# Finish stage: the PSUM turn order, the split of modulation between ScalarE and VectorE, and the order of SyncE stores

A Trainium2 kernel in raw Bass, reviewed for correctness before it was run.

## The reference

~~~python
import jax, jax.numpy as jnp
from jax import lax
import numpy as np
D_MODEL = 1024
BATCH = 1
SEQ = 128
DEPTH = 2
DEC_BATCH = 1
DEC_SEQ = 256
PAST_LEN = 128
GRID_W = 64
HEAD_DIM = 64
ATT_DIM = D_MODEL // 2
RWKV_DIM = D_MODEL // 4
CONV_DIM = D_MODEL // 4
MIX_DIM = ATT_DIM + RWKV_DIM + CONV_DIM
ATT_HEADS = ATT_DIM // HEAD_DIM
ATT_KV_HEADS = 2
ATT_GROUP = ATT_HEADS // ATT_KV_HEADS
KV_DIM = ATT_KV_HEADS * HEAD_DIM
WINDOW = 128
ATT_BLOCK = 128
ROPE_THETA = 10000.0
RWKV_HEADS = RWKV_DIM // HEAD_DIM
W_RANK = 32
A_RANK = 32
G_RANK = 64
RWKV_LNX_EPS = 64e-5
CONV_WIDTH = 3
CONV_GROUPS = CONV_DIM // HEAD_DIM
PEER_HEADS = 8
PEER_NKEYS = 128
PEER_EXPERTS = PEER_NKEYS * PEER_NKEYS
PEER_TOPK = 16
PEER_DKEY = 256
PEER_HALF = PEER_DKEY // 2
PEER_CHUNK = 128
LN_EPS = 1e-5
ALPHA = (2 * DEPTH) ** 0.25
BETA = (8 * DEPTH) ** -0.25
NEG = -1e30
IN_WIDTHS = (ATT_DIM, KV_DIM, KV_DIM,
             RWKV_DIM, RWKV_DIM, RWKV_DIM, 2 * W_RANK, 2 * A_RANK, G_RANK,
             CONV_DIM, CONV_DIM, CONV_DIM)
IN_TOTAL = sum(IN_WIDTHS)
SPLIT_POINTS = tuple(int(s) for s in np.cumsum(IN_WIDTHS)[:-1])
kernel_name = 'hybrid_diffusion_rwkv7_conv_swa_peer_step'
def layer_norm(x, g, b, eps=LN_EPS):
    xf = x.astype(jnp.float32)
    mu = jnp.mean(xf, axis=-1, keepdims=True)
    var = jnp.mean(jnp.square(xf - mu), axis=-1, keepdims=True)
    return ((xf - mu) * lax.rsqrt(var + eps)).astype(x.dtype) * g + b
def _rope_axis(x, pos):
    half = x.shape[-1] // 2
    freqs = ROPE_THETA ** (-jnp.arange(half, dtype=jnp.float32) / half)
    ang = pos.astype(jnp.float32)[:, None] * freqs[None, :]
    cos = jnp.cos(ang)[None, :, None, :]
    sin = jnp.sin(ang)[None, :, None, :]
    x1, x2 = x[..., :half], x[..., half:]
    return jnp.concatenate([x1 * cos - x2 * sin, x1 * sin + x2 * cos], axis=-1).astype(x.dtype)
def rope_2d(x):
    n = x.shape[1]
    rows = n // GRID_W
    t = jnp.arange(rows * GRID_W)
    row, col = t // GRID_W, t % GRID_W
    ax = x.shape[-1] // 2
    return jnp.concatenate([_rope_axis(x[..., :ax], row), _rope_axis(x[..., ax:], col)], axis=-1)
def context_attention(q, k, v, sink):
    b, c = q.shape[:2]
    qg = q.reshape(b, c, ATT_KV_HEADS, ATT_GROUP, HEAD_DIM)
    s = jnp.einsum('bqhgd,bkhd->bhgqk', qg, k).astype(jnp.float32) * (HEAD_DIM ** -0.5)
    sink_l = jnp.broadcast_to(sink.astype(jnp.float32).reshape(1, ATT_KV_HEADS, ATT_GROUP, 1, 1), s.shape[:-1] + (1,))
    p = jax.nn.softmax(jnp.concatenate([sink_l, s], axis=-1), axis=-1)[..., 1:].astype(v.dtype)
    out = jnp.einsum('bhgqk,bkhd->bqhgd', p, v)
    return out.reshape(b, c, ATT_DIM)
def window_attention(q, k, v, ck, cv, sink):
    b, s = q.shape[:2]
    nb = s // ATT_BLOCK
    c = ck.shape[1]
    qb = q.reshape(b, nb, ATT_BLOCK, ATT_KV_HEADS, ATT_GROUP, HEAD_DIM)
    def band(t):
        tb = t.reshape(b, nb, ATT_BLOCK, ATT_KV_HEADS, HEAD_DIM)
        tp = jnp.pad(tb, ((0, 0), (1, 1), (0, 0), (0, 0), (0, 0)))
        return jnp.concatenate([tp[:, :-2], tp[:, 1:-1], tp[:, 2:]], axis=2)
    kw, vw = band(k), band(v)
    scale = HEAD_DIM ** -0.5
    s_win = jnp.einsum('bnqhgd,bnkhd->bnhgqk', qb, kw).astype(jnp.float32) * scale
    s_ctx = jnp.einsum('bnqhgd,bchd->bnhgqc', qb, ck).astype(jnp.float32) * scale
    qi = jnp.arange(ATT_BLOCK)[:, None]
    kj = jnp.arange(3 * ATT_BLOCK)[None, :]
    rel = kj - ATT_BLOCK - qi
    kpos = (jnp.arange(nb)[:, None, None] - 1) * ATT_BLOCK + kj[None]
    mask = (jnp.abs(rel) <= WINDOW)[None] & (kpos >= 0) & (kpos < s)
    s_win = jnp.where(mask[None, :, None, None], s_win, NEG)
    sink_l = jnp.broadcast_to(sink.astype(jnp.float32).reshape(1, 1, ATT_KV_HEADS, ATT_GROUP, 1, 1), s_ctx.shape[:-1] + (1,))
    p = jax.nn.softmax(jnp.concatenate([sink_l, s_ctx, s_win], axis=-1), axis=-1).astype(v.dtype)
    p_ctx, p_win = p[..., 1:1 + c], p[..., 1 + c:]
    out = jnp.einsum('bnhgqc,bchd->bnqhgd', p_ctx, cv) + jnp.einsum('bnhgqk,bnkhd->bnqhgd', p_win, vw)
    return out.reshape(b, s, ATT_DIM)
def rwkv_scan(r, w, k, v, a, b, s0, reverse):
    xs = tuple(jnp.moveaxis(z.astype(jnp.float32), 1, 0) for z in (r, w, k, v, a, b))
    def step(s, inp):
        r_t, w_t, k_t, v_t, a_t, b_t = inp
        sa = jnp.einsum('bhij,bhj->bhi', s, a_t)
        s = s * w_t[:, :, None, :] + sa[..., None] * b_t[:, :, None, :] + v_t[..., None] * k_t[:, :, None, :]
        return s, jnp.einsum('bhij,bhj->bhi', s, r_t)
    s_fin, ys = lax.scan(step, s0.astype(jnp.float32), xs, reverse=reverse)
    return jnp.moveaxis(ys, 0, 1), s_fin
def rwkv_time_mix(r, k, v, w_down, a_down, g_down, s0, w0, w_up, a0, a_up, g_up, k_k, k_a, r_k, lnx_g, lnx_b):
    bsz, t = r.shape[:2]
    def heads(z):
        return z.reshape(bsz, t, RWKV_HEADS, HEAD_DIM)
    kk = heads(k * k_k).astype(jnp.float32)
    kk = kk * lax.rsqrt(jnp.maximum(jnp.sum(kk * kk, axis=-1, keepdims=True), 1e-24))
    rh, vh = heads(r), heads(v)
    rk_h = r_k.reshape(RWKV_HEADS, HEAD_DIM)
    ys, bonus, finals = [], [], []
    for d in range(2):
        w_log = -jax.nn.softplus(-(w0[d] + jnp.tanh(w_down[..., d * W_RANK:(d + 1) * W_RANK]) @ w_up[d])) - 0.5
        w = jnp.exp(-jnp.exp(w_log.astype(jnp.float32)))
        a = jax.nn.sigmoid(a0[d] + a_down[..., d * A_RANK:(d + 1) * A_RANK] @ a_up[d])
        kd = heads(k * (1.0 + (a - 1.0) * k_a))
        y, s_fin = rwkv_scan(rh, heads(w), kd, vh, -kk, kk * heads(a).astype(jnp.float32), s0[:, d], reverse=(d == 1))
        ys.append(y)
        finals.append(s_fin)
        bonus.append(jnp.sum(rh * kd * rk_h, axis=-1, keepdims=True) * vh)
    y = ys[0] + ys[1]
    mu = jnp.mean(y, axis=-1, keepdims=True)
    var = jnp.mean(jnp.square(y - mu), axis=-1, keepdims=True)
    yn = ((y - mu) * lax.rsqrt(var + RWKV_LNX_EPS)).reshape(bsz, t, RWKV_DIM).astype(r.dtype) * lnx_g + lnx_b
    g = jax.nn.sigmoid(g_down) @ g_up
    out = (yn + (bonus[0] + bonus[1]).reshape(bsz, t, RWKV_DIM)) * g
    return out, jnp.stack(finals, axis=1).astype(r.dtype)
def short_conv(bg, cg, u, w):
    z = cg * u
    zp = jnp.pad(z, ((0, 0), (1, 1), (0, 0)))
    y = w[0] * zp[:, :-2] + w[1] * zp[:, 1:-1] + w[2] * zp[:, 2:]
    return bg * y
def peer_ffn(h, wq, subkeys, u_tab, v_tab):
    b, s, d = h.shape
    xc = h.reshape(-1, PEER_CHUNK, d)
    def chunk(xt):
        q = (xt @ wq).reshape(PEER_CHUNK, PEER_HEADS, 2, PEER_HALF)
        sc = jnp.einsum('thpd,hpnd->thpn', q, subkeys).astype(jnp.float32)
        s_top, i_top = lax.top_k(sc, PEER_TOPK)
        cand = (s_top[:, :, 0, :, None] + s_top[:, :, 1, None, :]).reshape(PEER_CHUNK, PEER_HEADS, PEER_TOPK * PEER_TOPK)
        cidx = (i_top[:, :, 0, :, None] * PEER_NKEYS + i_top[:, :, 1, None, :]).reshape(PEER_CHUNK, PEER_HEADS, PEER_TOPK * PEER_TOPK)
        f_s, f_i = lax.top_k(cand, PEER_TOPK)
        e = jnp.take_along_axis(cidx, f_i, axis=-1)
        g = jax.nn.softmax(f_s, axis=-1).astype(xt.dtype)
        act = jax.nn.gelu(jnp.einsum('thkd,td->thk', u_tab[e], xt))
        return jnp.einsum('thk,thkd->td', g * act, v_tab[e])
    return lax.map(chunk, xc).reshape(b, s, d)
def trunk_layer(x, mod, ctx, w_in, w_out, sink, rw_w0, rw_w_up, rw_a0, rw_a_up, rw_g_up, rw_kk, rw_ka, rw_rk,
                rw_lnx_g, rw_lnx_b, conv_w, ln1_g, ln1_b, ln2_g, ln2_b, peer_wq, peer_subkeys, peer_u, peer_v):
    sh1, sc1, g1, sh2, sc2, g2 = jnp.split(mod, 6, axis=-1)
    b, s = x.shape[:2]
    h = x * (1.0 + sc1) + sh1
    p = h @ w_in
    aq, ak, av, rr, rk, rv, wd, ad, gd, cb, cc, cu = jnp.split(p, SPLIT_POINTS, axis=-1)
    aq = aq.reshape(b, s, ATT_HEADS, HEAD_DIM)
    ak = ak.reshape(b, s, ATT_KV_HEADS, HEAD_DIM)
    av = av.reshape(b, s, ATT_KV_HEADS, HEAD_DIM)
    if ctx is None:
        att = context_attention(aq, ak, av, sink)
        s0 = jnp.zeros((b, 2, RWKV_HEADS, HEAD_DIM, HEAD_DIM), jnp.float32)
    else:
        ck, cv, s0 = ctx
        att = window_attention(rope_2d(aq), rope_2d(ak), av, ck, cv, sink)
    rw, s_fin = rwkv_time_mix(rr, rk, rv, wd, ad, gd, s0, rw_w0, rw_w_up, rw_a0, rw_a_up, rw_g_up,
                              rw_kk, rw_ka, rw_rk, rw_lnx_g, rw_lnx_b)
    cvo = short_conv(cb, cc, cu, conv_w)
    mix = jnp.concatenate([att, rw, cvo], axis=-1) @ w_out
    x = layer_norm(ALPHA * x + g1 * mix, ln1_g, ln1_b)
    h = x * (1.0 + sc2) + sh2
    x = layer_norm(ALPHA * x + g2 * peer_ffn(h, peer_wq, peer_subkeys, peer_u, peer_v), ln2_g, ln2_b)
    if ctx is None:
        return x, (ak, av, s_fin)
    return x, None
def setup_inputs(seed: int = 0) -> dict:
    key = jax.random.key(seed)
    ks = jax.random.split(key, 40)
    f32 = jnp.float32
    D = D_MODEL
    def nrm(i, shape, scale=1.0):
        return scale * jax.random.normal(ks[i], shape, f32)
    return {
        'x_prompt': nrm(0, (BATCH, SEQ, D)),
        'x_sample': nrm(1, (DEC_BATCH, DEC_SEQ, D)),
        'cache_k': nrm(2, (DEC_BATCH, DEPTH, PAST_LEN, ATT_KV_HEADS, HEAD_DIM)),
        'cache_v': nrm(3, (DEC_BATCH, DEPTH, PAST_LEN, ATT_KV_HEADS, HEAD_DIM)),
        'state_rwkv': nrm(4, (DEC_BATCH, DEPTH, 2, RWKV_HEADS, HEAD_DIM, HEAD_DIM), 0.3),
        'c': nrm(5, (DEC_BATCH, D)),
        'c_ctx': nrm(6, (D,)),
        'ln_in_g': 1.0 + nrm(7, (D,), 0.02),
        'ln_in_b': nrm(8, (D,), 0.02),
        'w_ada': nrm(9, (DEPTH, D, 6 * D), 0.5 * D ** -0.5),
        'b_ada': nrm(10, (DEPTH, 6 * D), 0.02),
        'w_in': nrm(11, (DEPTH, D, IN_TOTAL), D ** -0.5),
        'w_out': nrm(12, (DEPTH, MIX_DIM, D), BETA * MIX_DIM ** -0.5),
        'att_sink': nrm(13, (DEPTH, ATT_HEADS), 0.5),
        'rw_w0': jax.random.uniform(ks[14], (DEPTH, 2, RWKV_DIM), f32, -6.0, 0.0),
        'rw_w_up': nrm(15, (DEPTH, 2, W_RANK, RWKV_DIM), 0.1),
        'rw_a0': nrm(16, (DEPTH, 2, RWKV_DIM), 0.5),
        'rw_a_up': nrm(17, (DEPTH, 2, A_RANK, RWKV_DIM), 0.5 * A_RANK ** -0.5),
        'rw_g_up': nrm(18, (DEPTH, G_RANK, RWKV_DIM), G_RANK ** -0.5),
        'rw_kk': 0.85 + nrm(19, (DEPTH, RWKV_DIM), 0.1),
        'rw_ka': 1.0 + nrm(20, (DEPTH, RWKV_DIM), 0.1),
        'rw_rk': nrm(21, (DEPTH, RWKV_DIM), 0.1),
        'rw_lnx_g': 1.0 + nrm(22, (DEPTH, RWKV_DIM), 0.02),
        'rw_lnx_b': nrm(23, (DEPTH, RWKV_DIM), 0.02),
        'conv_w': nrm(24, (DEPTH, CONV_WIDTH, CONV_DIM), CONV_WIDTH ** -0.5),
        'ln1_g': 1.0 + nrm(25, (DEPTH, D), 0.02),
        'ln1_b': nrm(26, (DEPTH, D), 0.02),
        'ln2_g': 1.0 + nrm(27, (DEPTH, D), 0.02),
        'ln2_b': nrm(28, (DEPTH, D), 0.02),
        'peer_wq': nrm(29, (DEPTH, D, PEER_HEADS * PEER_DKEY), D ** -0.5),
        'peer_subkeys': nrm(30, (DEPTH, PEER_HEADS, 2, PEER_NKEYS, PEER_HALF), PEER_HALF ** -0.5),
        'peer_u': nrm(31, (DEPTH, PEER_EXPERTS, D), D ** -0.5),
        'peer_v': nrm(32, (DEPTH, PEER_EXPERTS, D), BETA),
    }
def reference(x_prompt, x_sample, cache_k, cache_v, state_rwkv, c, c_ctx, ln_in_g, ln_in_b, w_ada, b_ada,
              w_in, w_out, att_sink, rw_w0, rw_w_up, rw_a0, rw_a_up, rw_g_up, rw_kk, rw_ka, rw_rk,
              rw_lnx_g, rw_lnx_b, conv_w, ln1_g, ln1_b, ln2_g, ln2_b, peer_wq, peer_subkeys, peer_u, peer_v):
    xp = layer_norm(x_prompt, ln_in_g, ln_in_b)
    xs = layer_norm(x_sample, ln_in_g, ln_in_b)
    ks, vs, sts = [], [], []
    for l in range(DEPTH):
        mod_ctx = (jax.nn.silu(c_ctx) @ w_ada[l] + b_ada[l])[None, None, :]
        mod_lat = (jax.nn.silu(c) @ w_ada[l] + b_ada[l])[:, None, :]
        wl = (w_in[l], w_out[l], att_sink[l], rw_w0[l], rw_w_up[l], rw_a0[l], rw_a_up[l], rw_g_up[l],
              rw_kk[l], rw_ka[l], rw_rk[l], rw_lnx_g[l], rw_lnx_b[l], conv_w[l], ln1_g[l], ln1_b[l],
              ln2_g[l], ln2_b[l], peer_wq[l], peer_subkeys[l], peer_u[l], peer_v[l])
        xp, (k_l, v_l, s_l) = trunk_layer(xp, mod_ctx, None, *wl)
        ks.append(k_l)
        vs.append(v_l)
        sts.append(s_l)
        xs, _ = trunk_layer(xs, mod_lat, (cache_k[:, l], cache_v[:, l], state_rwkv[:, l]), *wl)
    new_k = jnp.stack(ks, axis=1)
    new_v = jnp.stack(vs, axis=1)
    new_s = jnp.stack(sts, axis=1)
    return (xp, xs, new_k, new_v, new_s)
_drawn_inputs = setup_inputs
def setup_inputs(seed=0):
    import zlib
    import numpy as np
    out = dict(_drawn_inputs(seed))
    spreads = {}
    factors = {'cache_k': 6.156,
     'cache_v': 5.569,
     'state_rwkv': 8.0,
     'att_sink': 41.878,
     'rw_lnx_g': 43.432,
     'rw_lnx_b': 44.083}
    for name, (base, spread) in spreads.items():
        noise = np.random.default_rng([zlib.crc32(name.encode()), seed]).standard_normal(out[name].shape)
        drawn = base * np.exp(spread * noise) if base else spread * noise
        out[name] = __import__('jax').numpy.asarray(drawn.astype(out[name].dtype))
    for name, factor in factors.items():
        out[name] = (out[name] * factor).astype(out[name].dtype)
    return out
~~~

## The kernel before

This version passed the check below.

Parts that the change does not touch are left out, as marked.

~~~python
import numpy as np
import concourse.bass as bass
from concourse import mybir
from concourse.alu_op_type import AluOpType as ALU
from contextlib import ExitStack
ACT = mybir.ActivationFunctionType
AX = mybir.AxisListType
F32, F32R, BF16, U32 = mybir.dt.float32, mybir.dt.float32r, mybir.dt.bfloat16, mybir.dt.uint32
P = 128
D = 1024
KD = D // P
DEPTH = 2
TILES = 3
TOK = TILES * P
SEQ_OF_TILE = (0, 1, 1)
HD = 64
RANK = 32
CHUNK = 64
N_LEVELS = 6
HEADS = 8
N_IN = 20
QB, KB, VB, RB, RKB, RVB, WAB, GB, CBB, CCB, CUB = 0, 4, 5, 6, 8, 10, 12, 13, 14, 16, 18
NEG = -1e30
LN_EPS, LNX_EPS = 1e-5, 64e-5
ALPHA = (2 * DEPTH) ** 0.25
TOPK = 16
NK = 128
PH = 8
JG = 32
JSTEP = TOK * 1 // JG
SLOTS = 4
PIECE = 2048
N_ADA, N_PIN, N_POUT, N_PQ, N_PEXP = 24, 10, 4, 8, 128
AT_IN = 0
AT_OUT = AT_IN + N_PIN
AT_Q = AT_OUT + N_POUT
AT_ADA = AT_Q + N_PQ
N_GATE2 = D // (PIECE // KD)
N_EARLY = N_ADA - N_GATE2
AT_EXP = AT_ADA + N_EARLY
NW_ADA = PIECE // KD
NEXT = DEPTH - 1
# ... lines 43 to 60 left out
def norm_steps(nc, dve, link, x, stats, mv, rstd, var_ready, std_ready, count, g, b, out):
# ... lines 62 to 64 left out
    link(nc.vector.bn_aggr(mv, stats))
    nc.vector.tensor_scalar(mv[:, 1:2], mv[:, 1:2], LN_EPS, None, ALU.add).then_inc(var_ready, 1)
    dve.wait_ge(std_ready, count)
    link(nc.vector.reciprocal(rstd, rstd))
# ... lines 69 to 77 left out
def make_core(nc, ctx, dram):
    c = Core()
    c.nc, c.dram = nc, dram
    sb = lambda name, shape, dt=F32: ctx.enter_context(nc.sbuf_tensor(name, shape, dt))
    sem = lambda name: ctx.enter_context(nc.semaphore(name))
# ... lines 83 to 89 left out
    c.x_dram = nc.dram_tensor("x_between_blocks", [TILES, P, D], F32, kind="Internal").ap()
    c.gate_dram = nc.dram_tensor("gate_rows", [DEPTH + 1, 2, 2, D], F32, kind="Internal").ap()
# ... lines 92 to 105 left out
def ada_product(c, s, pe, rows, piece_full, count, ring_slot, n, first=0):
# ... lines 107 to 114 left out
    ins.then_inc(s.full[b], 1)
def ada_copy(c, s, act, rows, n, first=0):
    b, r = s.steps.at("ada", n)
    act.wait_ge(s.full[b], r + 1)
# ... lines 119 to 130 left out
def ada_columns(c, s, dve):
# ... lines 132 to 134 left out
    c.nc.vector.tensor_copy(c.mod_cols[:, 0::2], cols[:, 0::2])
    c.nc.vector.tensor_scalar(c.mod_cols[:, 1::2], cols[:, 1::2], 1.0, None, ALU.add).then_inc(s.free[b], 1)
def store_gate(c, s, act, rows, which, place, stored):
    for n in range(N_GATE2):
        b, r = s.steps.at("ada", (8, N_EARLY)[which] + n)
        act.wait_ge(s.free[b], r + 1)
    act.dma_start(place, rows).then_inc(stored, 16)
def gate_place(c, l, which):
    return c.gate_dram[bass.ds(l, 1), which].rearrange("a s n -> (a s) n")
def begin(c):
    nc, dram = c.nc, c.dram
    with ExitStack() as ctx:
# ... lines 147 to 152 left out
        S = s.named
# ... lines 154 to 157 left out
        with nc.Block() as block:
# ... lines 159 to 171 left out
            def _(act):
# ... lines 173 to 179 left out
                for t in range(TILES):
                    act.wait_ge(S["var_ready"], t + 1)
                    nc.scalar.activation(rstd[:, t:t + 1], mv[:, t, 1:2], ACT.Sqrt).then_inc(S["std_ready"], 1)
                    ada_copy(c, s, act, rows, t)
                for n in range(TILES, N_ADA):
                    ada_copy(c, s, act, rows, n)
                for t in range(TILES):
                    act.wait_ge(S["normed"], t + 1)
                    act.dma_start(c.x_dram[t], x[:, t, :]).then_inc(S["stored"], 16)
                for which, q in enumerate((2, 5)):
                    store_gate(c, s, act, rows[:, q * D:(q + 1) * D], which, c.gate_dram[0, which], S["gates_stored"])
                b, r = s.steps.at("cols")
                act.wait_ge(s.free[b], r + 1)
                for t in range(TILES):
                    modulate(c, s, act, 0, t, 1)
                act.wait_ge(S["gates_stored"], 32)
                act.wait_ge(S["stored"], 16 * TILES)
            @block.vector
            def _(dve):
                link = in_order(dve, S["vdone"])
                nc.vector.memset(c.ones[:, :], 1.0)
                dve.wait_ge(S["exp_ready"], 1)
                link(nc.vector.tensor_scalar(cexp[:, :, :], cexp[:, :, :], 1.0, None, ALU.add))
                link(nc.vector.reciprocal(cexp[:, :, :], cexp[:, :, :]))
                nc.vector.tensor_tensor(c.silu[:, :, :], cond[:, :, :], cexp[:, :, :], ALU.mult).then_inc(S["cond_ready"], 1)
                dve.wait_ge(S["x_in"], 16 * TILES)
                dve.wait_ge(S["gb_in"], 16 * 3)
                for t in range(TILES):
                    norm_steps(nc, dve, link, x[:, t, :], stats[:, t, :], mv[:, t, :], rstd[:, t:t + 1], S["var_ready"],
                               S["std_ready"], t + 1, gb[:, 0, :], gb[:, 1, :], x[:, t, :]).then_inc(S["normed"], 1)
                ada_columns(c, s, dve)
                b, r = s.steps.at("cols")
                dve.wait_ge(s.free[b], r + 1)
                for t in range(TILES):
                    modulate(c, s, dve, 0, t, 0)
            @block.tensor
            def _(pe):
# ... lines 217 to 221 left out
                ada_transposes(c, s, pe, rows)
                pe.wait_ge(S["normed"], TILES)
                for t in range(TILES):
                    transpose_x(c, s, pe, x, t)
        clear(nc, s.sems)
class Stage:
    def __init__(self, c, ctx, name, turns, semaphores, banks=8):
        self.nc, self.ctx, self.name = c.nc, ctx, name
        self.steps = Turns(turns, banks)
        self.bank = [ctx.enter_context(c.nc.psum_tensor(f"{name}_bank{i}", [P, 512], F32)) for i in range(banks)]
        self.sems = []
# ... lines 233 to 235 left out
    def sem(self, name):
        self.sems.append(self.ctx.enter_context(self.nc.semaphore(f"{self.name}_{name}")))
        return self.sems[-1]
    def sb(self, name, shape, dt=F32):
        return self.ctx.enter_context(self.nc.sbuf_tensor(f"{self.name}_{name}", shape, dt))
def in_order(eng, done):
    count = [0]
    def link(ins):
        count[0] += 1
        ins.then_inc(done, 1)
        eng.wait_ge(done, count[0])
    return link
def project(c, l, pT, att, rw):
    nc, dram = c.nc, c.dram
    turns = [("proj", b) for b in range(N_IN)]
    with ExitStack() as ctx:
        s = Stage(c, ctx, "project", turns, ["w_high", "w_low", "h_high", "h_low"])
        at, bank, full, free, S = s.steps.at, s.bank, s.full, s.free, s.named
        hs = s.sb("hs", [P, 2, KD, TOK], F32R)
# ... lines 255 to 289 left out
PASSES = ((0, 0), (0, 1), (1, 0))
def split_high(c, s, act, first, m, ws, used=None):
    n = first + m
    act.wait_ge(c.ring_full[slot(n)], filled(n))
    if used is not None:
        b, r = used
        act.wait_ge(s.full[b], r + 1)
    c.nc.scalar.copy(ws[:, m % ws.shape[1], 0, :], c.ring[:, slot(n), :]).then_inc(s.named["w_high"], 1)
def split_low(c, s, dve, first, m, ws):
    dve.wait_ge(s.named["w_high"], m + 1)
    b = m % ws.shape[1]
    c.nc.vector.tensor_tensor(ws[:, b, 1, :], c.ring[:, slot(first + m), :], ws[:, b, 0, :].bitcast(F32),
                              ALU.subtract).then_inc(s.named["w_low"], 1)
def refill(c, s, sp, l, first, count):
    for m in range(count):
        sp.wait_ge(s.named["w_low"], m + 1)
        fill_slot(c, sp, l, first + m + SLOTS)
def split_rows_high(c, s, act, source, hs, tiles=range(TILES)):
    for t in tiles:
        cols = slice(t * P, (t + 1) * P)
        c.nc.scalar.copy(hs[:, 0, :, cols], source[:, :, cols]).then_inc(s.named["h_high"], 1)
def split_rows_low(c, s, dve, source, hs, tiles=range(TILES)):
    for t in tiles:
        dve.wait_ge(s.named["h_high"], t + 1)
        cols = slice(t * P, (t + 1) * P)
        c.nc.vector.tensor_tensor(hs[:, 1, :, cols], source[:, :, cols], hs[:, 0, :, cols].bitcast(F32),
                                  ALU.subtract).then_inc(s.named["h_low"], 1)
def weight_blocks_times_h(c, s, pe, n, turn, ws, hs):
    b, r = turn
    pe.wait_ge(s.named["w_low"], n // 2 + 1)
    pe.wait_ge(s.free[b], r)
    w = ws[:, (n // 2) % 2].rearrange("p s (h k n) -> p s h k n", h=2, k=KD)
    for k in range(KD):
        for i, (a, v) in enumerate(PASSES):
            ins = c.nc.tensor.matmul(s.bank[b][:, 0:TOK], w[:, a, n % 2, k, :], hs[:, v, k, :],
                                     start=(k == 0 and i == 0), stop=(k == KD - 1 and i == 2))
    ins.then_inc(s.full[b], 1)
def feature_turns(t):
    return [("xT", t, h) for h in range(2)]
def transpose_x(c, s, pe, x, t):
    for h in range(2):
        b, r = s.steps.at("xT", t, h)
        pe.wait_ge(s.free[b], r)
        for k in range(4):
            f = 4 * h + k
            ins = c.nc.tensor.transpose(s.bank[b][:, k * P:(k + 1) * P], x[:, t, f * P:(f + 1) * P], c.ident[:, :])
        ins.then_inc(s.full[b], 1)
def modulate(c, s, eng, q, t, h):
    b, r = s.steps.at("xT", t, h)
    eng.wait_ge(s.full[b], r + 1)
    for k in range(4):
        f, seq = 4 * h + k, SEQ_OF_TILE[t]
        out, block = c.hT[:, f, t * P:(t + 1) * P], s.bank[b][:, k * P:(k + 1) * P]
        shift, scale = (c.mod_cols[:, 2 * q + i, f, seq:seq + 1] for i in range(2))
        if h == 0:
            ins = c.nc.vector.tensor_scalar(out, block, scale, shift, ALU.mult, ALU.add)
        else:
            ins = c.nc.scalar.activation(out, block, ACT.Identity, bias=shift, scale=scale)
    ins.then_inc(s.free[b], 1)
class Tables:
    pass
def attention_tables(c, ctx):
    sb = lambda name, shape: ctx.enter_context(c.nc.sbuf_tensor("att_" + name, shape, F32))
    a = Tables()
    a.cosT, a.sinT, a.rotate = sb("cosT", [P, 2 * P]), sb("sinT", [P, 2 * P]), sb("rotate", [P, P])
    a.mask, a.sink, a.conv_w = sb("mask", [P, 2, 3 * P]), sb("sink", [P, HEADS]), sb("conv_w", [P, 2, 3])
    a.cacheT, a.vkey = sb("cacheT", [P, P]), sb("vkey", [P, 1 + TILES, P])
    return a
def load_attention_tables(c, eng, l, a):
    whole = lambda tensor: tensor[tuple(slice(None) for _ in tensor.shape)]
    for tensor, name in ((a.cosT, "cosT"), (a.sinT, "sinT"), (a.rotate, "rotate"), (a.mask, "att_mask")):
        eng.dma_start(whole(tensor), c.dram[name]).then_inc(c.att_tables_in, 16)
    for tensor, name in ((a.sink, "sink"), (a.conv_w, "conv_w"), (a.cacheT, "cache_kT")):
        eng.dma_start(whole(tensor), layer_row(c.dram[name], l)).then_inc(c.att_tables_in, 16)
    eng.dma_start(a.vkey[:, 0, :], layer_row(c.dram["cache_v"], l)).then_inc(c.att_tables_in, 16)
def attention(c, l, pT, mixT, tables):
    nc, dram = c.nc, c.dram
    turns = [("rot", b) for b in range(5)] + [("avT",)]
    order = [("scores", 0)] + [part for t in range(1, TILES) for part in (("scores", t), ("values", t - 1))]
    order += [("values", TILES - 1)]
    for what, t in order:
        if what == "scores":
            turns += [("score", t, h) for h in range(HEADS)]
        else:
            for b in range(5):
                turns += ([("probT", t, b, g) for g in range(2)] if b < 4 else []) + ([("att", t, b - 1)] if b > 0 else [])
    CONV = ((0, P), (P, TOK))
    with ExitStack() as ctx:
        s = Stage(c, ctx, "att", turns, ["k_out", "k_stored", "vdone", "pdone", "adone", "maxed", "expd",
                                         "sums", "scaled", "att_done", "conv_cols", "sink_exp"])
        at, bank, full, free, S = s.steps.at, s.bank, s.full, s.free, s.named
        cosT, sinT, rotate, mask, sink = tables.cosT, tables.sinT, tables.rotate, tables.mask, tables.sink
        conv_w, cacheT, vkey, tables_in = tables.conv_w, tables.cacheT, tables.vkey, c.att_tables_in
        turned = s.sb("turned", [P, 5, 2 * P])
# ... lines 384 to 393 left out
        with nc.Block() as block:
# ... lines 395 to 400 left out
            def _(pool):
# ... lines 402 to 404 left out
                for g in range(2):
                    link(nc.gpsimd.tensor_scalar(mixT[:, 6 + g, :], z[:, g, :], conv_w[:, g, 1:2], None, ALU.mult))
                for g in range(2):
                    for w, src, dst in ((0, 0, 1), (2, 1, 0)):
                        link(nc.gpsimd.tensor_scalar(z1[:, g, :], z[:, g, :], conv_w[:, g, w:w + 1], None, ALU.mult))
                        for lo, hi in CONV:
                            n = hi - lo - 1
# ... lines 412 to 416 left out
            def _(act):
# ... lines 418 to 420 left out
                for what, t in order:
                    nk = 1 if t == 0 else 3
                    if what == "scores":
                        act.wait_ge(S["maxed"], t + 1)
# ... lines 425 to 440 left out
            def _(dve):
# ... lines 442 to 452 left out
                for what, t in order:
                    nk = 1 if t == 0 else 3
                    if what == "scores":
                        if t >= 2:
                            b, r = at("att", t - 2, 3)
                            dve.wait_ge(full[b], r + 1)
                        for h in range(HEADS):
                            b, r = at("score", t, h)
                            dve.wait_ge(full[b], r + 1)
                            if t == 0:
                                ins = nc.vector.tensor_scalar(prob[:, 0, h, 0:P], bank[b][:, 0:P], HD ** -0.5, None, ALU.mult)
                            else:
                                ins = nc.vector.scalar_tensor_tensor(prob[:, t % 2, h, :], bank[b][:, 0:3 * P], HD ** -0.5,
                                                                     mask[:, t - 1, :], ALU.mult, ALU.add)
# ... lines 467 to 471 left out
                        link(nc.vector.tensor_tensor(row[:, t, 0, :], row[:, t, 0, :], sink[:, :], ALU.max))
                        nc.vector.tensor_scalar(row[:, t, 1, :], row[:, t, 0, :], -1.0, None, ALU.mult)
                        nc.vector.tensor_tensor(row[:, t, 3, :], sink[:, :], row[:, t, 0, :], ALU.subtract).then_inc(S["maxed"], 1)
                        continue
# ... lines 476 to 478 left out
                    for h in (0, 4, 1, 5, 2, 6, 3, 7):
                        ins = nc.vector.tensor_scalar(prob[:, t % 2, h, 0:nk * P], prob[:, t % 2, h, 0:nk * P],
                                                      row[:, t, 4, h:h + 1], None, ALU.mult)
                        ins.then_inc(S["scaled"], 1)
                    for bb in range(4):
# ... lines 484 to 487 left out
            def _(pe):
                pe.wait_ge(tables_in, 16 * 8)
                for b5 in range(5):
                    b, r = at("rot", b5)
                    pe.wait_ge(free[b], r)
                    nc.tensor.matmul(bank[b][:, 0:2 * P], rotate[:, :], pT[:, b5, P:TOK], start=True, stop=True).then_inc(full[b], 1)
                b, r = at("avT")
                pe.wait_ge(free[b], r)
# ... lines 496 to 540 left out
DECAY = float(np.exp(-0.5))
def rwkv_tables(c, ctx):
    sb = lambda name, shape: ctx.enter_context(c.nc.sbuf_tensor("rwkv_" + name, shape, F32))
# ... lines 544 to 547 left out
    return a
def load_rwkv_tables(c, eng, l, a):
    for tensor, name in ((a.cols, "cols"), (a.w_up, "w_up"), (a.g_up, "g_up")):
        eng.dma_start(tensor[:, :], layer_row(c.dram[name], l)).then_inc(c.rwkv_tables_in, 16)
    eng.dma_start(a.headones[:, :], c.dram["headones"]).then_inc(c.rwkv_tables_in, 16)
    eng.dma_start(a.resets[:, :], c.dram["resets"]).then_inc(c.rwkv_tables_in, 16)
    eng.dma_start(a.gram_mask[:, :, :], c.dram["gram_mask"]).then_inc(c.rwkv_tables_in, 16)
    eng.dma_start(a.level_mask[:, :, :, :], c.dram["level_mask"]).then_inc(c.rwkv_tables_in, 16)
def rwkv(c, l, pT, mixT, tables):
    nc, dram = c.nc, c.dram
# ... lines 558 to 560 left out
    GH = [(g, hh) for g in range(2) for hh in range(2)]
    GT = [(g, t) for g in range(2) for t in range(TILES)]
# ... lines 563 to 584 left out
    with ExitStack() as ctx:
# ... lines 586 to 600 left out
        M = s.sb("M", [P, 2, 2, TILES, 4, P])
        Ak = s.sb("Ak", [P, 2, 2, TILES, P])
        Dm, DT, Ym = (s.sb(n, [P, 2, 2, TILES, P]) for n in ("Dm", "DT", "Ym"))
        GW, H = s.sb("GW", [P, 2, TILES, 2 * P]), s.sb("H", [P, 2, TILES, P])
# ... lines 605 to 608 left out
        AR = [AR0, pT[:, 0:4, :].rearrange("p (w g) n -> p g w n", w=2)]
        Bf, Kf = [c.hT[:, 4:6, :], rate[1]], [c.hT[:, 6:8, :], t_inv]
        r_, k_, v_ = pT[:, RB:RB + 2, :], pT[:, RKB:RKB + 2, :], pT[:, RVB:RVB + 2, :]
        ET = s.sb("ET", [P, 2, TILES, 2, P])
        F = Ym[:, :, :, :, :].rearrange("p g h t n -> p (g h t) n")
        QT = Ak[:, :, 0, :, :]
# ... lines 615 to 621 left out
        with nc.Block() as block:
# ... lines 623 to 714 left out
            def _(dve):
# ... lines 716 to 722 left out
                for g in range(2):
                    b, r = at("kk2", g)
                    dve.wait_ge(full[b], r + 1)
                    nc.vector.tensor_scalar(t_exc[:, g, :], bank[b][:, 0:TOK], 1e-24, None, ALU.max).then_inc(free[b], 1)
                dve.wait_ge(S["kk_root"], 1)
                link(nc.vector.reciprocal(t_exc, t_exc))
# ... lines 729 to 900 left out
            def _(pe):
# ... lines 902 to 904 left out
                for g in range(2):
                    b, r = at("kk2", g)
                    pe.wait_ge(free[b], r)
                    mm(bank[b][:, 0:TOK], headones[:, :], t_inc[:, g, :], start=True, stop=True).then_inc(full[b], 1)
                pe.wait_ge(S["squashed"], 2)
                for d in range(2):
                    for name, base in (("decay", 0), ("rate", 2 * RANK)):
                        rows = slice(base + RANK * d, base + RANK * d + RANK)
                        for g in range(2):
                            b, r = at(name, d, g)
                            pe.wait_ge(free[b], r)
                            mm(bank[b][:, 0:TOK], w_up[rows, g * P:(g + 1) * P], pT[rows, WAB, :], start=True, stop=True).then_inc(full[b], 1)
                for g in range(2):
                    b, r = at("gate", g)
                    pe.wait_ge(free[b], r)
                    mm(bank[b][:, 0:TOK], g_up[:, g * P:(g + 1) * P], pT[0:HD, GB, :], start=True, stop=True).then_inc(full[b], 1)
                for g in range(2):
                    b, r = at("vT", g)
# ... lines 923 to 1046 left out
                for name, src in (("bonus", t_inc), ("mean", y), ("var", t_inc)):
                    if name == "var":
                        pe.wait_ge(S["centred"], 1)
                    for g in range(2):
                        b, r = at(name, g)
                        pe.wait_ge(free[b], r)
                        mm(bank[b][:, 0:TOK], headones[:, :], src[:, g, :], start=True, stop=True).then_inc(full[b], 1)
        clear(nc, s.sems + [c.rwkv_tables_in])
def output(c, l, pT, mixT):
# ... lines 1056 to 1058 left out
    NW = PIECE // KD
    with ExitStack() as ctx:
# ... lines 1061 to 1067 left out
        with nc.Block() as block:
            @block.sync
            def _(sp):
                load_for_norm(c, l, sp, S["x_in"], (x, gates, gb), 0, "ln1")
                refill(c, s, sp, l, AT_OUT, N_POUT)
                for t in range(TILES):
                    sp.wait_ge(S["normed"], t + 1)
                    sp.dma_start(c.x_dram[t], x[:, t, :]).then_inc(S["stored"], 16)
                sp.wait_ge(S["stored"], 16 * TILES)
            @block.scalar
            def _(act):
# ... lines 1079 to 1090 left out
            def _(dve):
# ... lines 1092 to 1098 left out
                for t in range(TILES):
# ... lines 1100 to 1110 left out
                    norm_steps(nc, dve, link, x[:, t, :], stats[:, t, :], mv[:, t, :], rstd[:, t:t + 1], S["var_ready"],
                               S["std_ready"], t + 1, gb[:, 0, :], gb[:, 1, :], x[:, t, :]).then_inc(S["normed"], 1)
                    if t != 0:
                        modulate(c, s, dve, 1, 0 if t == 1 else 2, 0)
            @block.tensor
            def _(pe):
                def products(t, n):
# ... lines 1118 to 1126 left out
                    ins.then_inc(full[b], 1)
                def features(t):
                    pe.wait_ge(S["normed"], t + 1)
                    transpose_x(c, s, pe, x, t)
                for t in range(2):
# ... lines 1132 to 1140 left out
LOADS_FOR_NORM = TILES + 4
NORM_IN = LOADS_FOR_NORM * D
def norm_inputs(buffer):
    view = lambda at, n: buffer[:, at * D:(at + n) * D].rearrange("p (t n) -> p t n", t=n)
    return view(0, TILES), view(TILES, 2), view(TILES + 2, 2)
def load_for_norm(c, l, eng, loaded, views, which, name):
    x, gates, gb = views
    for t in range(TILES):
        eng.dma_start(x[:, t, :], c.x_dram[t]).then_inc(loaded, 16)
    for i in range(2):
        gate = c.gate_dram[bass.ds(l, 1), which, i]
        eng.dma_start(gates[:, i, :], gate.rearrange("a n -> (a n)").partition_broadcast(P)).then_inc(loaded, 16)
    for i in range(2):
        eng.dma_start(gb[:, i, :], layer_row(c.dram[name], l)[i].partition_broadcast(P)).then_inc(loaded, 16)
SHORT = 4
LONG_ROWS = SHORT * TOPK
CAND = LONG_ROWS + (TOPK - SHORT) * SHORT
def routing(c, l, xs, route):
    nc, dram = c.nc, c.dram
    HP = 2 * PH
# ... lines 1161 to 1168 left out
    with ExitStack() as ctx:
# ... lines 1170 to 1196 left out
        with nc.Block() as block:
# ... lines 1198 to 1252 left out
            def _(dve):
                link = in_order(dve, S["vdone"])
                V = nc.vector
# ... lines 1256 to 1374 left out
def experts(c, l, xs, route, acc, W, late):
    nc, dram = c.nc, c.dram
    STEPS = NK
    BT = TOK // JG
    UN = 4
    with ExitStack() as ctx:
        sem = lambda name: ctx.enter_context(nc.semaphore("exp_" + name))
        sb = lambda name, shape, dt=F32: ctx.enter_context(nc.sbuf_tensor("exp_" + name, shape, dt))
# ... lines 1383 to 1389 left out
        act_bank = ctx.enter_context(nc.psum_tensor("exp_act", [P, 512], F32))
        w_bank = ctx.enter_context(nc.psum_tensor("exp_w", [P, 512], F32))
# ... lines 1392 to 1398 left out
        U_PIECE, V_PIECE = (0, 2), (1, 3)
# ... lines 1400 to 1405 left out
        PER = JG // UN
        CHUNKS = STEPS // JG
        def main_loop(eng, body):
            for chunk in range(CHUNKS):
                with eng.Fori(0, PER - (chunk == CHUNKS - 1)) as it8:
# ... lines 1411 to 1414 left out
        with nc.Block() as block:
            @block.sync
            def _(sp):
                sp.dma_start(iota[:, :], dram["iota"]).then_inc(iota_in, 16)
                with sp.Fori(1, STEPS // UN) as it:
                    for q in range(4):
                        steps_split = it * UN - UN + 2 * (q // 2 + 1)
                        if q % 2 == 0:
                            sp.wait_ge(u_lo, steps_split)
                        else:
                            sp.wait_ge(v_lo, steps_split * 2 + 1)
                        src = dram["uv"[q % 2]][bass.ds(l, 1), bass.ds(it * 2 + q // 2, 1)]
# ... lines 1427 to 1476 left out
            def _(dve):
                V = nc.vector
                def build_one_hot(m, it8, u, base):
# ... lines 1480 to 1485 left out
                    for n in range(BT):
                        ins = V.tensor_scalar(Ai[:, u % 2, n, :], iota[:, 0:NK], route[:, 0, bass.ds(tok + n, 1)], None, ALU.is_equal)
                    ins.then_inc(ai_ready, 1)
                def store_w(m, it8, u, buf):
# ... lines 1490 to 1507 left out
                def step(it, it8, chunk, u, j, last):
                    if chunk < CHUNKS - 1:
                        build_one_hot(j + JG, it8, u, (chunk + 1) * JG)
                    elif not last:
                        split_u(it + (u + 1) // UN, (u + 1) % UN, j + 1)
                    dve.wait_ge(gelu_done, j + 2)
# ... lines 1514 to 1525 left out
            def _(pe):
# ... lines 1527 to 1536 left out
                def add_v(buf, first=False, last=False):
                    for h in range(2):
                        cols = slice(512 * h, 512 * h + 512)
                        for t in range(TILES):
                            tok = slice(t * P, (t + 1) * P)
                            for n, (a, v) in enumerate(((0, 0), (0, 1), (1, 0))):
                                ins = mm(acc[2 * t + h][:, :], was[:, buf, a, tok], Vs[:, v, cols],
                                         start=False, stop=last and n == 2)
                        ins.then_inc(acc_done, 1)
                pe.wait_ge(zeroed, 2)
                credits = [act_done, act_done, w_done, w_done, acc_done, None]
                for i, credit in enumerate(credits):
                    ins = mm(acc[i][:, :], was[:, 1, 0, 0:P], Vs[:, 0, 0:512], start=True, stop=False)
                    if credit is not None:
                        ins.then_inc(credit, 1)
                with pe.Fori(0, JG // UN) as it8:
                    for u in range(UN):
                        build_w(it8 * UN + u, u)
                def step(it, it8, chunk, u, j, last):
                    pe.wait_ge(u_lo, j + 1)
                    pe.wait_ge(gelu_done, j + 1)
                    for k in range(KD):
                        for n, (a, v) in enumerate(((0, 0), (0, 1), (1, 0))):
                            ins = mm(act_bank[:, 0:TOK], Us[:, u % 2, a, k * P:(k + 1) * P], xs[:, v, k, :],
                                     start=(k == 0 and n == 0), stop=(k == KD - 1 and n == 2))
                    ins.then_inc(act_done, 1)
                    pe.wait_ge(wa_lo, j + 1)
                    pe.wait_ge(v_lo, 2 * j + 1)
                    add_v((u + 1) % 2)
                    if chunk < CHUNKS - 1:
                        build_w(j + JG, u)
                main_loop(pe, step)
                pe.wait_ge(wa_lo, STEPS + 1)
                pe.wait_ge(v_lo, 2 * STEPS + 1)
                add_v(1, last=True)
        clear(nc, sems + c.ring_full)
def finish(c, l, acc, late):
    nc, dram = c.nc, c.dram
    G = N_EARLY
    turns = [("ada", G), ("ada", G + 1)] + feature_turns(0) + [("ada", G + 2), ("ada", G + 3)]
    turns += feature_turns(1) + feature_turns(2)
    with ExitStack() as ctx:
        s = Stage(c, ctx, "finish", turns, ["bias_in", "gate_stored", "vdone", "var_ready", "std_ready", "normed", "stored"], banks=2)
        S = s.named
        (x, gates, gb), x_in = late, c.late_in
        piece_full = [s.sem(f"piece_full{i}") for i in range(SLOTS)]
        part, gate_rows = s.sb("part", [P, TILES, D]), s.sb("gate_rows", [2, D])
        stats, mv, rstd = s.sb("stats", [P, TILES, 12]), s.sb("mv", [P, TILES, 2]), s.sb("rstd", [P, TILES])
        with nc.Block() as block:
            @block.scalar
            def _(act):
                def root(t):
                    act.wait_ge(S["var_ready"], t + 1)
                    nc.scalar.activation(rstd[:, t:t + 1], mv[:, t, 1:2], ACT.Sqrt).then_inc(S["std_ready"], 1)
                act.dma_start(gate_rows[0:1, :], dram["b_ada"][NEXT:NEXT + 1, 5 * D:6 * D]).then_inc(S["bias_in"], 16)
                root(0)
                for n in (G, G + 1):
                    ada_copy(c, s, act, gate_rows, n, G)
                root(1)
                modulate(c, s, act, 0, 0, 1)
                root(2)
                for n in (G + 2, G + 3):
                    ada_copy(c, s, act, gate_rows, n, G)
                store_gate(c, s, act, gate_rows[:, :], 1, gate_place(c, l + 1, 1), S["gate_stored"])
                for t in range(1, TILES):
                    modulate(c, s, act, 0, t, 1)
                act.wait_ge(S["gate_stored"], 16)
            @block.sync
            def _(sp):
                for n in range(N_GATE2):
                    sp.dma_start(c.ring[:, slot(n), :], dram["w_ada"][NEXT, G + n]).then_inc(piece_full[slot(n)], 16)
                for n in range(SLOTS):
                    b, r = s.steps.at("ada", G + n)
                    sp.wait_ge(s.full[b], r + 1)
                    fill_slot(c, sp, NEXT, n)
                for t in range(TILES):
                    sp.wait_ge(S["normed"], t + 1)
                    sp.dma_start(c.x_dram[t], x[:, t, :]).then_inc(S["stored"], 16)
                    sp.dma_start(dram["y"][t], x[:, t, :]).then_inc(S["stored"], 16)
                sp.wait_ge(S["stored"], 32 * TILES)
            @block.vector
            def _(dve):
                link = in_order(dve, S["vdone"])
                dve.wait_ge(x_in, 16 * LOADS_FOR_NORM)
                for t in range(TILES):
                    for h in range(2):
                        cols = slice(512 * h, 512 * h + 512)
                        ins = nc.vector.tensor_tensor(part[:, t, cols], acc[2 * t + h][:, :], gates[:, SEQ_OF_TILE[t], cols], ALU.mult)
                    link(ins)
                    link(nc.vector.scalar_tensor_tensor(x[:, t, :], x[:, t, :], ALPHA, part[:, t, :], ALU.mult, ALU.add))
                    norm_steps(nc, dve, link, x[:, t, :], stats[:, t, :], mv[:, t, :], rstd[:, t:t + 1], S["var_ready"],
                               S["std_ready"], t + 1, gb[:, 0, :], gb[:, 1, :], x[:, t, :]).then_inc(S["normed"], 1)
                    if t > 0:
                        modulate(c, s, dve, 0, t - 1, 0)
                modulate(c, s, dve, 0, TILES - 1, 0)
            @block.tensor
            def _(pe):
                def features(t):
                    pe.wait_ge(S["normed"], t + 1)
                    transpose_x(c, s, pe, x, t)
                pe.wait_ge(S["bias_in"], 16)
                for n in range(N_GATE2):
                    ada_product(c, s, pe, gate_rows, piece_full[slot(n)], 16, slot(n), G + n, G)
                    if n == 1:
                        features(0)
                features(1)
                features(2)
        clear(nc, s.sems + [x_in])
def build(nc, dram):
    with ExitStack() as ctx:
        c = make_core(nc, ctx, dram)
        begin(c)
        with nc.Fori(0, DEPTH) as l:
            with ExitStack() as mid:
                pT = mid.enter_context(nc.sbuf_tensor("pT", [P, N_IN, TOK], F32))
                mixT = mid.enter_context(nc.sbuf_tensor("mixT", [P, KD, TOK], F32))
                rw = rwkv_tables(c, mid)
                with ExitStack() as until_attention:
                    att = attention_tables(c, until_attention)
                    project(c, l, pT, att, rw)
                    attention(c, l, pT, mixT, att)
                rwkv(c, l, pT, mixT, rw)
                output(c, l, pT, mixT)
            with ExitStack() as mid:
                xs = mid.enter_context(nc.sbuf_tensor("xs", [P, 2, KD, TOK], F32R))
                route = mid.enter_context(nc.sbuf_tensor("route", [P, 5, TOK], BF16))
                routing(c, l, xs, route)
                acc = [mid.enter_context(nc.psum_tensor(f"acc{i}", [P, 512], F32)) for i in range(6)]
                W = mid.enter_context(nc.sbuf_tensor("W", [P, 2, TOK, JG], F32))
                late = norm_inputs(W[:, 0].rearrange("p t n -> p (t n)"))
                experts(c, l, xs, route, acc, W, late)
                finish(c, l, acc, late)
def shape_constants():
    f = np.float32
    half = HD // 4
    freqs = (f(10000.0) ** (-np.arange(half, dtype=f) / f(half))).astype(f)
    t = np.arange(2 * P)
    cosT, sinT = np.zeros((HD, 2 * P), f), np.zeros((HD, 2 * P), f)
    rot = np.zeros((P, P), f)
    for axis, pos in enumerate((t // HD, t % HD)):
        ang = pos.astype(f)[None, :] * freqs[:, None]
        for part in range(2):
            lo = axis * 2 * half + part * half
            cosT[lo:lo + half], sinT[lo:lo + half] = np.cos(ang), np.sin(ang)
    for head in range(2):
        for axis in range(2):
            for i in range(half):
                a = head * HD + axis * 2 * half + i
                rot[a + half, a], rot[a, a + half] = -1.0, 1.0
    q, k = np.arange(P)[:, None], np.arange(2 * P)[None, :]
    mask = np.zeros((P, 2, 3 * P), f)
    for n in range(2):
        mask[:, n, P:] = np.where(np.abs(k - (q + n * P)) <= 128, 0.0, NEG)
    s_, t_ = np.arange(P)[:, None], np.arange(P)[None, :]
    same = (s_ // CHUNK) == (t_ // CHUNK)
    gram, level = np.zeros((P, 2, 4, P), f), np.zeros((P, 2, N_LEVELS, P), f)
    for d in range(2):
        before = (s_ < t_) if d == 0 else (s_ > t_)
        strict, incl = same & before, same & (before | (s_ == t_))
        gram[:, d, 0], gram[:, d, 1], gram[:, d, 2], gram[:, d, 3] = strict, incl, strict, incl
# ... lines 1697 to 1700 left out
    return {
        "ident": np.eye(P, dtype=f), "cosT": np.tile(cosT, (2, 1)), "sinT": np.tile(sinT, (2, 1)), "rotate": rot,
        "att_mask": mask, "gram_mask": gram.reshape(P, 2, 4 * P), "level_mask": level,
        "headones": (s_ // HD == t_ // HD).astype(f), "resets": resets,
        "iota16": np.tile(np.arange(TOPK, dtype=f), (P, 1)),
    }
def lay_out(i):
    L = DEPTH
    cat, tile = np.concatenate, np.ascontiguousarray
    def blocks(w, n):
        N = w.shape[2]
# ... lines 1712 to 1721 left out
    out = {
# ... lines 1723 to 1731 left out
        "cache_v": i["cache_v"][0].reshape(L, P, P),
        "sink": np.repeat(i["att_sink"][:, None, :], P, axis=1),
        "conv_w": tile(i["conv_w"].reshape(L, 3, 2, P).transpose(0, 3, 2, 1)),
        "cols": cat([halves(i[n]) for n in ("rw_w0", "rw_a0", "rw_kk", "rw_ka", "rw_rk", "rw_lnx_g", "rw_lnx_b")]
# ... lines 1736 to 1744 left out
OUTS = {"y": [TILES, P, D], "new_k": [DEPTH, P, P], "new_v": [DEPTH, P, P], "new_state_T": [DEPTH, 2, 4, HD, HD]}
def kernel(**inputs):
# ... lines 1747 to 1750 left out
    arrays["iota"] = np.tile(np.arange(NK + JG, dtype=np.float32), (P, 1)).astype(ml_dtypes.bfloat16)
    nc = bacc.Bacc("TRN2", target_bir_lowering=False, num_devices=1)
    dram = {k: nc.dram_tensor("in_" + k, v.shape, mybir.dt.from_np(v.dtype), kind="ExternalInput").ap() for k, v in arrays.items()}
    dram.update({k: nc.dram_tensor("out_" + k, v, F32, kind="ExternalOutput").ap() for k, v in OUTS.items()})
# ... lines 1755 to 1757 left out
    return (y[0:1], y[1:3].reshape(1, 2 * P, D),
            nk.transpose(0, 2, 1).reshape(1, DEPTH, P, 2, HD), nv.transpose(0, 2, 1).reshape(1, DEPTH, P, 2, HD),
            r["out_new_state_T"].transpose(0, 1, 2, 4, 3)[None])
~~~

## The change

The last stage of a layer alternates gate products with transposes of the normalised tiles over two PSUM banks. The change starts the transposes of tiles 0 and 1 one gate product earlier. It gives both halves of tiles 0 and 1 to ScalarE, so that VectorE goes from one normalisation to the next without waiting on PSUM. SyncE also stores each tile as it becomes ready instead of after all ring refills.

~~~diff
--- before.py
+++ after.py
@@ -333,16 +333,17 @@
         for k in range(4):
             f = 4 * h + k
             ins = c.nc.tensor.transpose(s.bank[b][:, k * P:(k + 1) * P], x[:, t, f * P:(f + 1) * P], c.ident[:, :])
         ins.then_inc(s.full[b], 1)
-def modulate(c, s, eng, q, t, h):
+def modulate(c, s, eng, q, t, h, scalar=None):
+    scalar = h == 1 if scalar is None else scalar
     b, r = s.steps.at("xT", t, h)
     eng.wait_ge(s.full[b], r + 1)
     for k in range(4):
         f, seq = 4 * h + k, SEQ_OF_TILE[t]
         out, block = c.hT[:, f, t * P:(t + 1) * P], s.bank[b][:, k * P:(k + 1) * P]
         shift, scale = (c.mod_cols[:, 2 * q + i, f, seq:seq + 1] for i in range(2))
-        if h == 0:
+        if not scalar:
             ins = c.nc.vector.tensor_scalar(out, block, scale, shift, ALU.mult, ALU.add)
         else:
             ins = c.nc.scalar.activation(out, block, ACT.Identity, bias=shift, scale=scale)
     ins.then_inc(s.free[b], 1)
@@ -1572,10 +1573,10 @@
         clear(nc, sems + c.ring_full)
 def finish(c, l, acc, late):
     nc, dram = c.nc, c.dram
     G = N_EARLY
-    turns = [("ada", G), ("ada", G + 1)] + feature_turns(0) + [("ada", G + 2), ("ada", G + 3)]
-    turns += feature_turns(1) + feature_turns(2)
+    turns = [("ada", G)] + feature_turns(0) + [("ada", G + 1), ("ada", G + 2)] + feature_turns(1)
+    turns += [("ada", G + 3)] + feature_turns(2)
     with ExitStack() as ctx:
         s = Stage(c, ctx, "finish", turns, ["bias_in", "gate_stored", "vdone", "var_ready", "std_ready", "normed", "stored"], banks=2)
         S = s.named
         (x, gates, gb), x_in = late, c.late_in
@@ -1589,18 +1590,20 @@
                     act.wait_ge(S["var_ready"], t + 1)
                     nc.scalar.activation(rstd[:, t:t + 1], mv[:, t, 1:2], ACT.Sqrt).then_inc(S["std_ready"], 1)
                 act.dma_start(gate_rows[0:1, :], dram["b_ada"][NEXT:NEXT + 1, 5 * D:6 * D]).then_inc(S["bias_in"], 16)
                 root(0)
-                for n in (G, G + 1):
-                    ada_copy(c, s, act, gate_rows, n, G)
                 root(1)
-                modulate(c, s, act, 0, 0, 1)
+                ada_copy(c, s, act, gate_rows, G, G)
+                for h in range(2):
+                    modulate(c, s, act, 0, 0, h, True)
+                ada_copy(c, s, act, gate_rows, G + 1, G)
                 root(2)
-                for n in (G + 2, G + 3):
-                    ada_copy(c, s, act, gate_rows, n, G)
+                ada_copy(c, s, act, gate_rows, G + 2, G)
+                for h in range(2):
+                    modulate(c, s, act, 0, 1, h, True)
+                ada_copy(c, s, act, gate_rows, G + 3, G)
                 store_gate(c, s, act, gate_rows[:, :], 1, gate_place(c, l + 1, 1), S["gate_stored"])
-                for t in range(1, TILES):
-                    modulate(c, s, act, 0, t, 1)
+                modulate(c, s, act, 0, 2, 1)
                 act.wait_ge(S["gate_stored"], 16)
             @block.sync
             def _(sp):
                 for n in range(N_GATE2):
@@ -1608,12 +1611,12 @@
                 for n in range(SLOTS):
                     b, r = s.steps.at("ada", G + n)
                     sp.wait_ge(s.full[b], r + 1)
                     fill_slot(c, sp, NEXT, n)
-                for t in range(TILES):
-                    sp.wait_ge(S["normed"], t + 1)
-                    sp.dma_start(c.x_dram[t], x[:, t, :]).then_inc(S["stored"], 16)
-                    sp.dma_start(dram["y"][t], x[:, t, :]).then_inc(S["stored"], 16)
+                    if n < TILES:
+                        sp.wait_ge(S["normed"], n + 1)
+                        sp.dma_start(c.x_dram[n], x[:, n, :]).then_inc(S["stored"], 16)
+                        sp.dma_start(dram["y"][n], x[:, n, :]).then_inc(S["stored"], 16)
                 sp.wait_ge(S["stored"], 32 * TILES)
             @block.vector
             def _(dve):
                 link = in_order(dve, S["vdone"])
@@ -1625,10 +1628,8 @@
                     link(ins)
                     link(nc.vector.scalar_tensor_tensor(x[:, t, :], x[:, t, :], ALPHA, part[:, t, :], ALU.mult, ALU.add))
                     norm_steps(nc, dve, link, x[:, t, :], stats[:, t, :], mv[:, t, :], rstd[:, t:t + 1], S["var_ready"],
                                S["std_ready"], t + 1, gb[:, 0, :], gb[:, 1, :], x[:, t, :]).then_inc(S["normed"], 1)
-                    if t > 0:
-                        modulate(c, s, dve, 0, t - 1, 0)
                 modulate(c, s, dve, 0, TILES - 1, 0)
             @block.tensor
             def _(pe):
                 def features(t):
@@ -1636,11 +1637,12 @@
                     transpose_x(c, s, pe, x, t)
                 pe.wait_ge(S["bias_in"], 16)
                 for n in range(N_GATE2):
                     ada_product(c, s, pe, gate_rows, piece_full[slot(n)], 16, slot(n), G + n, G)
-                    if n == 1:
+                    if n == 0:
                         features(0)
-                features(1)
+                    if n == 2:
+                        features(1)
                 features(2)
         clear(nc, s.sems + [x_in])
 def build(nc, dram):
     with ExitStack() as ctx:
~~~

## The check

The check is the build for the chip, then a run in the instruction-level simulator with its race detector on. The run must end, and the outputs must be finite and agree with the reference within bounds. The ways it can end:

A. it passes
B. a data race: two accesses to the same memory (SBUF, PSUM or DRAM) that nothing orders, a PSUM bank conflict among them
C. a semaphore race: a wait that different increments can meet, or an increment or clear that is not ordered with a wait and can change what the wait sees
D. deadlock or hang: instructions wait on each other for ever, whether the build finds the cycle, the simulator stops, or the run times out
E. NaN or inf turns up in an output or on the way
F. wrong values: finite, but they differ from the reference by more than the check allows
G. a read of memory that was never written or still holds another tile's data, or an access out of bounds
H. the build refuses the kernel: no space, an operand or instruction that the hardware rules do not allow, or a check of the builder such as low-precision accumulation
I. the chip stops the program with an error

## The review, before the run

The least trusted place is the two-bank rotation in `finish`. The turn list, the PE order, the ACT order and one DVE consumer must all agree there. `Turns` itself is left out; a turn's place modulo 2 is taken as the bank and its quotient as the round, as the `free[b] >= r` and `full[b] >= r + 1` waits imply.

**Turns, as (bank, round)**
- G is (0,0), xT00 is (1,0), xT01 is (0,1) and G+1 is (1,1).
- G+2 is (0,2), xT10 is (1,2), xT11 is (0,3) and G+3 is (1,3).
- xT20 is (0,4) and xT21 is (1,4).

PE issues G, `features(0)`, G+1, G+2, `features(1)`, G+3, `features(2)`. That is exactly the list order, so `full` rises in turn order.

**Increments of `free`**
- Bank 0: ACT copy G makes 1, ACT modulate (0,1) makes 2, ACT copy G+2 makes 3, ACT modulate (1,1) makes 4, DVE modulate (2,0) makes 5.
- Bank 1: ACT modulate (0,0) makes 1, copy G+1 makes 2, modulate (1,0) makes 3, copy G+3 makes 4, modulate (2,1) makes 5.
- The one DVE increment follows `full[0] >= 5`. PE reaches that only after `free[0] >= 4`, so no wait can be met by two different increments.
- `store_gate` waits for 1, 3 on bank 0 and 2, 4 on bank 1. These are the four copies, all earlier on ACT.

**Deadlock**
- ACT now runs `root(1)` before copy G, so it needs `var_ready >= 2`. DVE gets there needing only `x_in` and `std_ready >= 1`. No cycle.
- `root(2)` comes after copy G+1. G+1 needs `free[1] >= 1` from modulate (0,0), and `features(0)` needs `normed >= 1`. Neither depends on DVE's third tile.
- `features(1)` needs `normed >= 2`, which `root(1)` allows. xT10 needs `free[1] >= 2` from copy G+1. xT11 needs `free[0] >= 3` from copy G+2, which precedes ACT's wait for xT10.
- G+3 needs `free[1] >= 3`, and modulate (1,0) supplies it before copy G+3. xT20 and xT21 need 4 on their banks, from modulate (1,1) and copy G+3.

**SyncE**
- Refill waits become `full[0] >= 1`, `full[1] >= 2`, `full[0] >= 3`, `full[1] >= 4`. Each equals its gate product's own round plus one, so a ring slot is overwritten only after its matmuls.
- `if n < TILES` issues two stores for each of n = 0, 1, 2. Six DMAs make 96, and `32 * TILES` is 96.
- The interleaved `normed` waits only delay later refills, and nothing in this stage consumes those refills.
- `x_dram[n]` is written after `normed`, which follows the `x_in` wait for all seven loads.

**Coverage and races**
- ACT writes `hT` for (0,0), (0,1), (1,0), (1,1) and (2,1); DVE writes (2,0). Each part is written once and nothing in the block reads it.
- The next reader comes after the block ends, as before. ACT already wrote the `h == 1` half there.
- `mod_cols` is only read here.
- `rstd`, `mv`, `stats` and `part` are sliced per tile. Removing the DVE `modulate` removes no ordering they used, because `link` and `std_ready` remain.
- Each gate product reads the bias in `gate_rows` before `ada_copy` overwrites it, ordered by `full`.
- Six `acc` banks plus two stage banks make eight. Every rewrite of a stage bank waits on its last reader, so PE and a reader never share one.

**Other callers and numerics**
- With `scalar=None`, `scalar = h == 1` reproduces the old choice.
- ACT computes `scale * in + bias` with the same per-partition columns. The Trainium skill, "ScalarE: Activation LUTs", gives this as a single-rounding fp32 affine. The `h == 1` half already used that path, so only last-bit differences arise.
- Transposes followed by a gate product in the same bank already occurred in the old order, so PSUM accumulation state raises nothing new.

Chances: A 94%, B 1.5%, C 1%, D 1.5%, E 0.3%, F 1%, G 0.3%, H 0.3%, I 0.1%.

Forecast: A

## The result

The version failed with a semaphore race.

~~~text
SemaphoreRace: The program ends on core 0 but no engine of the core is ordered after these semaphore increments. Wait for each on core 0 before the program ends (a plain Pool drain also waits for Pool's own DMAs):
  semaphore $103 ring_full3: SP (I-11690) (incremented it to 16)
~~~

## The repair

A later version passed the same check. Against the failing version:

~~~diff
--- before.py
+++ after.py
@@ -1662,18 +1662,20 @@
             with ExitStack() as mid:
                 xs = mid.enter_context(nc.sbuf_tensor("xs", [P, 2, KD, TOK], F32R))
                 route = mid.enter_context(nc.sbuf_tensor("route", [P, 5, TOK], BF16))
                 routing(c, l, xs, route)
                 acc = [mid.enter_context(nc.psum_tensor(f"acc{i}", [P, 512], F32)) for i in range(6)]
                 W = mid.enter_context(nc.sbuf_tensor("W", [P, 2, TOK, JG], F32))
                 late = norm_inputs(W[:, 0].rearrange("p t n -> p (t n)"))
                 experts(c, l, xs, route, acc, W, late)
                 finish(c, l, acc, late)
+        for full in c.ring_full:
+            nc.sync.wait_ge(full, 16)
 def shape_constants():
     f = np.float32
     half = HD // 4
     freqs = (f(10000.0) ** (-np.arange(half, dtype=f) / f(half))).astype(f)
     t = np.arange(2 * P)
     cosT, sinT = np.zeros((HD, 2 * P), f), np.zeros((HD, 2 * P), f)
     rot = np.zeros((P, P), f)
     for axis, pos in enumerate((t // HD, t % HD)):
         ang = pos.astype(f)[None, :] * freqs[:, None]
~~~

## Why

**The fault.** The last refill of the weight ring now has nothing behind it and nothing that waits for it when the program ends. The fault is the combination of these lines in the SyncE part of `finish`:

- `for n in range(SLOTS):`, with `SLOTS = 4`
- `fill_slot(c, sp, NEXT, n)`
- `if n < TILES:`, with `TILES = 3`
- after the loop, `sp.wait_ge(S["stored"], 32 * TILES)`

**Order of events.**
- SP issues fill 0 and two stores of tile 0, then fill 1 and two stores of tile 1, then fill 2 and two stores of tile 2.
- At n = 3 it issues fill 3 alone, because `n < TILES` is false.
- It then waits for 96 on `stored`. Six stores of 16 supply that count, and all six were issued before fill 3, so the wait says nothing about fill 3.

A refill is normally waited for by its consumer, `act.wait_ge(c.ring_full[slot(n)], filled(n))` in `split_high`. For refills made in the first trip of `with nc.Fori(0, DEPTH) as l:`, that consumer is `project` in the second trip. Refills made in the second and last trip have none, because `build` ends after the loop.

The count agrees with the message. `experts` ends with `clear(nc, sems + c.ring_full)`, and one fill then takes `ring_full3` to 16.

**Why the old order passed.** All four fills were issued before all six stores on the same queue, and SP waited for every store. The Trainium skill, "DMA: Bandwidth & Descriptors", says a semaphore increment is a strongly ordered write that lands after every earlier write of that SDMA engine. It also says that a copy whose slowest dimension is 128 on both sides, as in these stores, uses all 16 engines. Full completion of a later store therefore covered the earlier fills.

The new order keeps that cover for slots 0 to 2 and loses it for slot 3, and the tool names only `ring_full3`. That the checker credits exactly this queue order is inferred from that pattern and the earlier pass.

**The repair.** It adds two lines after the layer loop: `for full in c.ring_full:` and `nc.sync.wait_ge(full, 16)`. The wait on slot 3 removes the fault, since SP cannot end before that fill has posted its full count. By the queue reasoning, the waits on slots 0 to 2 were already covered. They make the rule explicit instead of resting it on store order.

This cures the missing order rather than silencing the check, because it waits for the actual completion. The diff holds nothing else, so the turn order, the ScalarE modulation and the interleaved stores passed as they stood.

**Not settled.** The bodies of `fill_slot`, `slot` and `filled`, and the lines of `project` that would use the ring, are left out. Whether moving the last stores behind fill 3 would also pass is not run.

## On a chip

This run's outputs do not depend on the last fill, and SP waits for every `y` store, so wrong values here are unlikely. A fill still in flight at program end could write ring bytes or raise the semaphore under whatever runs next. The Trainium skill's DMA page asks that a DMA semaphore be 0 at first use, but nothing shown settles whether the runtime's end of program would let that happen.

## The review in hindsight

The review forecast a pass and gave C 1%. The step that stopped short, though true as far as it goes, reads: "The interleaved `normed` waits only delay later refills, and nothing in this stage consumes those refills." It noticed that the refills have no consumer in the stage and took this as safe. It never asked who waits for them after the last trip of the layer loop.

It also counted "Six DMAs make 96" and stopped at the equality. It did not ask which DMAs that wait covers, before the change and after.

Two visible facts were enough to raise the suspicion. `build` ends right after `with nc.Fori(0, DEPTH) as l:`, so the last trip's fills have no reader. And `if n < TILES:` inside `range(SLOTS)` leaves n = 3 with a fill and no store after it, where the old code had six stores behind it and a wait on all of them. The old wait on `stored` thus did a second job, which the reordering took away for one slot.

The bank rounds, deadlock order and coverage were worked through, and the later version passed with all of them unchanged.

## What to carry to other kernels

When DMAs on one queue are reordered, list for each semaphore increment which later wait covers it, including waits on other semaphores that cover it only through queue order. For those, check that the later DMA runs on every SDMA engine that the earlier one uses, since completion is not first-in, first-out per issuing engine. A prefetch in the last trip of a loop may have no consumer; if so, give its semaphore an explicit wait before the program ends. Where two interleaved loops have different trip counts, look at the left-over trip: what it issues may fall outside the final wait although every total still matches.
